# A change to a kernel

A Trainium2 kernel in raw Bass for eight cores. Each change is traced through the code before it is run; then its result is given, and at the end why.

## The inputs

From the reference program:

~~~python
D_MODEL = 1024
BATCH = 1
SEQ = 512
DEPTH = 1
RMS_EPS = 1e-6
N_MOD = 6
POOL_WINDOWS = (2, 4, 8, 16)
POOL_WIDTH = D_MODEL // 2
POOL_GROUP = POOL_WIDTH // len(POOL_WINDOWS)
MLA_HEADS = 8
QK_NOPE = D_MODEL // 16
QK_ROPE = D_MODEL // 32
V_HEAD = D_MODEL // 16
Q_LORA = D_MODEL // 4
KV_LORA = D_MODEL // 8
ROPE_THETA = 10000.0
Q_BLOCK = 128
MLA_WIDTH = MLA_HEADS * V_HEAD
IN_WIDTH = POOL_WIDTH + Q_LORA + KV_LORA + QK_ROPE + 2 * D_MODEL
PEER_HEADS = 8
PEER_KEYS = 128
PEER_EXPERTS = PEER_KEYS * PEER_KEYS
PEER_QUERY = 256
PEER_TOPK = 16
PEER_CHUNK = 128
kernel_name = "hybrid_pool_mla_peer_block"
_drawn_inputs = setup_inputs
def setup_inputs(seed: int = 0) -> dict:
    key = jax.random.key(seed)
    ks = jax.random.split(key, 24)
    L, D = DEPTH, D_MODEL
    def nrm(k, shape, scale):
        return jax.random.normal(k, shape, jnp.float32) * scale
    def gain(k, shape):
        return 1.0 + nrm(k, shape, 0.01)
    return {
        "x": nrm(ks[0], (BATCH, SEQ, D), 1.0),
        "c": nrm(ks[1], (BATCH, D), 1.0),
        "w_ada": nrm(ks[2], (L, D, N_MOD * D), 0.5 * D ** -0.5),
        "b_ada": nrm(ks[3], (L, N_MOD * D), 0.01),
        "g_pre1": gain(ks[4], (L, D)),
        "g_post1": gain(ks[5], (L, D)),
        "w_in": nrm(ks[6], (L, D, IN_WIDTH), D ** -0.5),
        "w_pool_group": nrm(ks[7], (L, len(POOL_WINDOWS), POOL_GROUP, POOL_GROUP), POOL_GROUP ** -0.5),
        "pool_scale": 1.0 + nrm(ks[8], (L, POOL_WIDTH), 0.1),
        "w_pool_o": nrm(ks[9], (L, POOL_WIDTH, D), POOL_WIDTH ** -0.5),
        "g_q_lat": gain(ks[10], (L, Q_LORA)),
        "w_q_up": nrm(ks[11], (L, Q_LORA, MLA_HEADS * (QK_NOPE + QK_ROPE)), Q_LORA ** -0.5),
        "g_kv_lat": gain(ks[12], (L, KV_LORA)),
        "w_kv_up": nrm(ks[13], (L, KV_LORA, MLA_HEADS * (QK_NOPE + V_HEAD)), KV_LORA ** -0.5),
        "w_mla_o": nrm(ks[14], (L, MLA_WIDTH, D), MLA_WIDTH ** -0.5),
        "w_out": nrm(ks[15], (L, D, D), D ** -0.5),
        "g_pre2": gain(ks[16], (L, D)),
        "g_post2": gain(ks[17], (L, D)),
        "w_query": nrm(ks[18], (L, D, PEER_HEADS * PEER_QUERY), D ** -0.5),
        "sub_keys1": nrm(ks[19], (L, PEER_HEADS, PEER_KEYS, PEER_QUERY // 2), (PEER_QUERY // 2) ** -0.5),
        "sub_keys2": nrm(ks[20], (L, PEER_HEADS, PEER_KEYS, PEER_QUERY // 2), (PEER_QUERY // 2) ** -0.5),
        "expert_u": nrm(ks[21], (L, PEER_EXPERTS, D), D ** -0.5),
        "expert_v": nrm(ks[22], (L, PEER_EXPERTS, D), 0.1),
    }
def setup_inputs(seed=0):
    import zlib
    import numpy as np
    out = dict(_drawn_inputs(seed))
    spreads = {}
    factors = {'g_pre1': 3.284, 'g_post1': 3.279, 'g_q_lat': 8.0, 'g_kv_lat': 6.67, 'g_post2': 8.0}
    for name, (base, spread) in spreads.items():
        noise = np.random.default_rng([zlib.crc32(name.encode()), seed]).standard_normal(out[name].shape)
        drawn = base * np.exp(spread * noise) if base else spread * noise
        out[name] = __import__('jax').numpy.asarray(drawn.astype(out[name].dtype))
    for name, factor in factors.items():
        out[name] = (out[name] * factor).astype(out[name].dtype)
    return out
~~~

## The kernel

This version passes the check below. Parts that the changes do not touch are left out, as marked.

~~~python
from contextlib import ExitStack
import concourse.bass as bass
from concourse import mybir
F32 = mybir.dt.float32
U32 = mybir.dt.uint32
ALU = mybir.AluOpType
ACT = mybir.ActivationFunctionType
AX_X = mybir.AxisListType.X
CORES = 8
P = 128
SEQ, D = 512, 1024
TOK = SEQ // CORES
ND = D // P
HALF = 512
POOL_G = 4
PAST = 16
WIN = PAST + TOK
Q_LORA, KV_LORA, ROPE = 256, 128, 32
KVR = KV_LORA + ROPE
LATW = KVR + Q_LORA
HEADS, NOPE, VH = 8, 64, 64
QK = NOPE + ROPE
PAIRS = HEADS // 2
KCH = SEQ // P
SM_SCALE = float(QK) ** -0.5
EPS = 1e-6
RH, TOPK, KEYS = 8, 16, 128
RPAIRS = RH // 2
SLOTS = RPAIRS * TOPK
NEG = -3.0e38
KH = 2
W_POOL = 0
W_GATE = W_POOL + KH
W_PO = W_GATE + 2 * 2 * KH
W_MO = W_PO + 2
W_OUT = W_MO + 2
W_QUERY = W_OUT + 2 * KH
N_W = W_QUERY + RPAIRS * KH
RING = 8
BLOCK = 4 * HALF
GAP = 128
SHIFT1, SCALE1, GATE1, SHIFT2, SCALE2, GATE2 = range(6)
CHUNKS = [(SCALE1, 0), (SHIFT1, 0), (SCALE1, 1), (SHIFT1, 1)]
CHUNKS += [(vec, half) for vec in (GATE1, SHIFT2, SCALE2, GATE2) for half in range(2)]
N_A = KH * len(CHUNKS)
A_ROWS = KH * 4
A_LAST = N_A - 2 * KH
STREAM = [("A", i) for i in range(A_ROWS)] + [("W", 0), ("W", 1)]
X_AFTER = (("A", 0), ("A", 3))
LAT_AFTER = (("A", 3), ("A", 5))
TABLES_AFTER = ("A", A_ROWS - 1)
# ... lines 52 to 58 left out
PLACE = {block: j for j, block in enumerate(STREAM)}
assert len(PLACE) == N_W + N_A
GAINS = (GATE1, SCALE2, GATE2)
ROWS_BANK = (4, 5, 4, 6)
GAIN_BANK = (7, None, 5, 1)
Q_AT = 192
NB = 8
TAIL = 3
FULL = SLOTS - TAIL
TAIL_ORDER = ((0, 0), (1, 0), (0, 1), (2, 0), (1, 1), (2, 1))
BUSY = 6
TAB = {}
TABW = 0
# ... lines 72 to 75 left out
KEEPW = 2 * P + TOPK
ROWW = SEQ + 3 * D
LATE_ADA = (6, 9, 12, 15)
assert len(LATE_ADA) == N_A - A_LAST
NWD = 4
def build(nc, xa_in, cg_in, b_ada, wstream, lat_w, tab_in, k_upT, row_in, keys, expert_uv, out):
    base = (nc.sbuf_base + 31) // 32 * 32
    ctx = ExitStack()
    with ctx:
        def sem(name):
            return ctx.enter_context(nc.semaphore(name))
        def at(name, kb, shape, dt=F32):
            return nc.alloc_sbuf_tensor_at(name, shape, dt, offset=base + int(kb * 1024))
        bank = [ctx.enter_context(nc.psum_tensor(f"bank{i}", [P, HALF], F32)) for i in range(8)]
# ... lines 90 to 140 left out
        SSZ, SSH, SSY, SPARE = 0, 1, 2, 3
        ring = at("ring", 101, [P, RING, 4, HALF])
        mod = at("mod", 165, [P, 6, D])
        sg = at("sg", 165, [P, 2, HALF])
# ... lines 145 to 150 left out
        ident = keep[:, 0:P]
        fold = keep[:, P:2 * P]
        iota = keep[:, 2 * P:KEEPW]
# ... lines 154 to 161 left out
        top_if = at("top_if", 74, [P, 2, TOPK])
        best_v = at("best_v", 74.125, [P, TOPK])
        best_c = at("best_c", 74.1875, [P, TOPK], U32)
        best_ab = at("best_ab", 74.25, [P, 2, TOPK], U32)
        best_abf = at("best_abf", 74.375, [P, 2, TOPK])
        picks = at("picks", 74.5, [P, 2, TOPK])
# ... lines 168 to 170 left out
        eidx = at("eidx", 75, [P, RPAIRS, TOPK], U32)
# ... lines 172 to 180 left out
        cand = at("cand", 96.5, [P, 2, TOPK, TOPK])
        qrow = at("qrow", 98.5, [P, 2 * KEYS])
        cand2 = at("cand2", 99.5, [P, TOPK * TOPK])
# ... lines 184 to 193 left out
        s_wused = sem("weight_block_used")
# ... lines 195 to 278 left out
        s_sc = sem("scores_ready")
        s_eidx = sem("experts_picked")
        s_bv = sem("picks_shifted")
        s_ge = sem("picks_exp")
# ... lines 283 to 292 left out
        s_chain = sem("dve_chain")
        halves = [slice(c * HALF, (c + 1) * HALF) for c in range(2)]
        tiles = [slice(e * TOK, (e + 1) * TOK) for e in range(2)]
        block = ctx.enter_context(nc.Block())
        def ring_ready(kind, b):
            j = PLACE[kind, b]
            return s_ring[j % RING], 16 * (j // RING + 1)
        def ring_slot(kind, b):
            return PLACE[kind, b] % RING
        def multiplied(b):
            return s_wused, b + 1
        @block.sync
        def _(sp):
            for j, (kind, b) in enumerate(STREAM):
                if j >= RING:
                    k0, b0 = STREAM[j - RING]
                    sp.wait_ge(s_ada if k0 == "A" else s_wused, b0 + 1)
                sp.dma_start(ring[:, j % RING, :, :], wstream[j, :, 0:BLOCK].rearrange("p (k n) -> p k n", k=4)
                             ).then_inc(s_ring[j % RING], 16)
                if (kind, b) in X_AFTER:
                    i = X_AFTER.index((kind, b))
                    c = (slice(0, 1), slice(1, KCH))[i]
                    sp.dma_start(xa[:, c, :, :], xa_in[:, c, :, :]).then_inc(s_x[i], 16)
                if (kind, b) in LAT_AFTER:
                    i = LAT_AFTER.index((kind, b))
                    k = slice(4 * i, 4 * i + 4)
                    sp.dma_start(latw[:, k, :], lat_w[:, k, :]).then_inc(s_lat_w[i], 16)
                if (kind, b) == TABLES_AFTER:
# ... lines 321 to 324 left out
                    sp.wait_ge(s_ctxp, 1)
                    sp.dma_start(key_sb[:], keys).then_inc(s_keys, 16)
            sp.wait_ge(s_fin, 1)
            sp.dma_start(out[:, 0:HALF // 2], h[:, 0:HALF // 2]).then_inc(s_out[0], 16)
            sp.wait_ge(s_out[0], 16)
            sp.wait_ge(s_out[1], 16)
        @block.gpsimd
        def _(pool):
            nc.gpsimd.memset(ones[:], 1.0).then_inc(s_ones, 1)
            pool.wait_ge(s_ones, 1)
            nc.gpsimd.affine_select(out=ident, in_=ones[:], pattern=[[-1, P]], compare_op=ALU.is_equal, fill=0.0, base=0,
                                    channel_multiplier=1).then_inc(s_ident, 1)
            nc.gpsimd.memset(mod[:, 2:6, :], 0.0).then_inc(s_zero_r, 1)
            nc.gpsimd.memset(eps[:], EPS).then_inc(s_eps, 1)
            pool.wait_ge(s_ident, 1)
            for e in range(2):
                nc.gpsimd.tensor_tensor(fold[:, tiles[e]], ident[:, tiles[0]], ident[:, tiles[1]], ALU.add).then_inc(s_fold, 1)
            nc.gpsimd.iota(iota, pattern=[[1, TOPK]], base=0, channel_multiplier=0, allow_small_or_imprecise_dtypes=True
                           ).then_inc(s_fold, 1)
            for k in range(1, 4):
                pool.wait_ge(s_sqx, k + 1)
                if k >= 2:
                    pool.wait_ge(s_sqs, k - 1)
                nc.gpsimd.tensor_tensor(sqx[:, 0, :], sqx[:, 0, :], sqx[:, k, :], ALU.add).then_inc(s_sqs, 1)
            for half in range(2):
                pool.wait_ge(s_modc, 2 * half + 2)
                for k in range(4 * half, 4 * half + 4):
                    nc.gpsimd.tensor_copy(shift_bc[:, k, :], mcol[:, 1, k:k + 1].to_broadcast([P, P])).then_inc(s_sbc, 1)
                if half == 0:
                    pool.wait_ge(s_sqd, 1)
                    pool.wait_ge(s_sqs, 3)
                    nc.gpsimd.tensor_tensor(sqx[:, 0, :], sqx[:, 0, :], sqx[:, 4, :], ALU.add).then_inc(s_sqs, 1)
            pool.wait_ge(s_tab, 16)
            pool.wait_ge(s_kvp, KCH)
            for i in range(2):
                nc.gpsimd.tensor_copy(wr[:, :, :, i * ROPE:(i + 1) * ROPE], wq[:, :, :, NOPE:QK]).then_inc(s_wr, 1)
            for n in range(FULL):
                p, k = divmod(n, TOPK)
                if k == 0:
                    pool.wait_ge(s_eidx, p + 1)
                if n >= NB:
                    pool.wait_ge(s_y, n - NB + 1)
                index = bass.IndirectOffsetOnAxis(ap=eidx[:, p, k:k + 1], axis=0)
                nc.gpsimd.indirect_dma_start(raw[:, n % NB].rearrange("p a d -> p (a d)"), None, expert_uv, index
                                             ).then_inc(s_got[n % NB], 16)
            pool.wait_ge(s_eidx, RPAIRS + 1)
            half_rows = expert_uv.rearrange("e (i d) -> (e i) d", i=2)
            for t, i in TAIL_ORDER:
                n = FULL + t
                if i == 0:
                    pool.wait_ge(s_y, n - NB + 1)
                index = bass.IndirectOffsetOnAxis(ap=last_idx[:, i, t:t + 1], axis=0)
                nc.gpsimd.indirect_dma_start(raw[:, n % NB, i, :], None, half_rows, index).then_inc(s_last[t][i], 16)
        @block.scalar
        def _(act):
            a = nc.scalar
            a.dma_start(cg_rows[:], cg_in).then_inc(s_c, 16)
            act.wait_ge(s_zero_c, 1)
            a.dma_start(mod[0:1, 0:2, :], b_ada[0:2, :].unsqueeze(0)).then_inc(s_bias, 16)
            act.wait_ge(s_csm, 1)
            a.activation(csm[:, 2, :], csm[:, 0, :], ACT.Sigmoid).then_inc(s_sig_c, 1)
            act.wait_ge(s_zero_r, 1)
            a.dma_start(mod[0:1, 2:6, :], b_ada[2:6, :].unsqueeze(0)).then_inc(s_bias_rows, 16)
            act.wait_ge(s_x[0], 16)
            a.activation(sqw[:], xa[:, 0, :, 0:WIN], ACT.Square).then_inc(s_sqw, 1)
            act.wait_ge(s_hT, 1)
            for e in range(2):
                a.activation(h[tiles[e], :], bank[5 + e][0:TOK, :], ACT.Copy).then_inc(s_h0, 1)
            act.wait_ge(s_var, 1)
            a.activation(rxw[:], rxw[:], ACT.Sqrt).then_inc(s_std, 1)
            act.wait_ge(s_x[1], 16)
            for k in range(ND):
                a.activation(sqx[:, k, :].rearrange("p (c n) -> p c n", c=KCH), xa[:, :, k, :], ACT.Square
                             ).then_inc(s_sqx, 1)
            for kh in range(KH):
                act.wait_ge(s_modc, 2 * kh + 1)
                if kh == 0:
                    act.wait_ge(s_xwn, 1)
                for k in range(4 * kh, 4 * kh + 4):
                    act.wait_ge(s_sqx, k + 1)
                    a.activation(xa[:, :, k, :], xa[:, :, k, :], ACT.Copy, scale=mcol[:, 0, k:k + 1]).then_inc(s_xs, 1)
            act.wait_ge(s_var, 2)
            a.activation(rrow[:], rrow[:], ACT.Sqrt).then_inc(s_std, 1)
            act.wait_ge(s_kvb, 1)
            a.activation(kvbias[:], bank[1][:, 0:KVR], ACT.Copy).then_inc(s_kvbias, 1)
# ... lines 410 to 444 left out
            for g in range(2):
                act.wait_ge(*multiplied(W_GATE + 4 * g + 3))
                a.activation(sg[:, g, :], bank[g][:], ACT.Sigmoid).then_inc(s_sg, 1)
            act.wait_ge(s_mtr, 1)
            a.activation(mT[:], bank[1][:].rearrange("p (k e t) -> p k e t", k=4, e=2), ACT.Copy).then_inc(s_mT, 1)
            def squares(rows, col):
                a.activation(junk[:], rows, ACT.Square, accum_out=stat[:, col:col + 1]).then_inc(s_sq, 1)
            def sqrt_table():
                a.activation(stat[:, SPARE:SPARE + 1], eps[:], ACT.Sqrt)
            def root(col, n):
                act.wait_ge(s_ss, n)
                a.activation(stat[:, col:col + 1], bank[7][:, 0:1], ACT.Sqrt, bias=eps[:], scale=1.0 / D
                             ).then_inc(s_std, 1)
            act.wait_ge(s_eps, 1)
            sqrt_table()
            act.wait_ge(*multiplied(W_OUT + 3))
            squares(bank[2][:], SSZ)
            root(SSZ, 1)
# ... lines 463 to 468 left out
            def query(p):
                act.wait_ge(*multiplied(W_QUERY + KH * p + 1))
                if p:
                    act.wait_ge(s_qtr, p)
                a.activation(qrow[:], bank[2 + p % 2][:, 0:2 * KEYS], ACT.Copy).then_inc(s_qrow, 1)
                act.wait_ge(s_qtr, p + 1)
                if p:
# ... lines 476 to 478 left out
                act.wait_ge(s_scr, p + 1)
                a.activation(sc[:, p, :, :], bank[5][:, 0:2 * KEYS].rearrange("p (s k) -> p s k", s=2), ACT.Copy
                             ).then_inc(s_sc, 1)
            def picks_exp(p):
                act.wait_ge(s_bv, p + 1)
                a.activation(gexp[:, 1, :], gexp[:, 0, :], ACT.Exp).then_inc(s_ge, 1)
            query(0)
            for e in range(2):
                act.wait_ge(s_dupp, e + 1)
                a.activation(xn2d[:, e, :], bank[6 if e == 0 else 1][:], ACT.Copy).then_inc(s_dup, 1)
            query(1)
            picks_exp(0)
            query(2)
            query(3)
            for n in range(SLOTS):
                p, k = divmod(n, TOPK)
                col = slice(n, n + 1)
                act.wait_ge(s_dot, n + 1)
                a.activation(gel[:, col], actv[:, col], ACT.Gelu_apprx_tanh).then_inc(s_gelu, 1)
# ... lines 498 to 515 left out
        def _(dve):
            v = nc.vector
            count = [0]
            def link(ins):
                count[0] += 1
                ins.then_inc(s_chain, 1)
                dve.wait_ge(s_chain, count[0])
            def scaled(o, rows, r, g):
                return v.scalar_tensor_tensor(o, rows, r, g, ALU.mult, ALU.mult)
            def mean(o, sums, n):
                v.tensor_scalar(o, sums, 1.0 / n, EPS, ALU.mult, ALU.add).then_inc(s_var, 1)
            def ada_block(i):
                q, kh = divmod(i, KH)
                vec, half = CHUNKS[q]
                m = mod[:, vec, halves[half]]
                dve.wait_ge(*ring_ready("A", i))
                for k in range(4):
                    last = v.scalar_tensor_tensor(m, ring[:, ring_slot("A", i), k, :],
                                                  csm[:, 2, 4 * kh + k:4 * kh + k + 1], m, ALU.mult, ALU.add)
                    if k < 3:
                        link(last)
                last.then_inc(s_ada, 1)
                dve.wait_ge(s_ada, i + 1)
            def ada_columns(q):
                dve.wait_ge(s_adc, q + 1)
                vec, half = CHUNKS[q]
                cols = slice(4 * half, 4 * half + 4)
                if vec == SCALE1:
                    v.scalar_tensor_tensor(mcol[:, 0, cols], bank[7][:, 0:4], 1.0, csm[:, 1, cols], ALU.add, ALU.mult
                                           ).then_inc(s_modc, 1)
                else:
                    v.tensor_copy(mcol[:, 1, cols], bank[7][:, 0:4]).then_inc(s_modc, 1)
            def ada_rows(vec):
                n = (GATE1, SHIFT2, SCALE2, GATE2).index(vec)
                dve.wait_ge(s_adp, n + 1)
                m, s = mod[:, vec, 0:HALF], bank[ROWS_BANK[n]][:]
                if vec == SHIFT2:
                    last = v.tensor_copy(m, s)
                else:
                    link(v.tensor_copy(m, bank[GAIN_BANK[n]][:]))
                    last = v.scalar_tensor_tensor(m, s, 1.0 if vec == SCALE2 else 0.0, m, ALU.add, ALU.mult)
                last.then_inc(s_mod, 1)
# ... lines 558 to 560 left out
            dve.wait_ge(s_sig_c, 1)
            link(v.tensor_tensor(csm[:, 2, :], csm[:, 0, :], csm[:, 2, :], ALU.mult))
            dve.wait_ge(s_bias, 16)
            ada_block(0)
# ... lines 565 to 568 left out
            dve.wait_ge(s_std, 1)
            link(v.reciprocal(rxw[:], rxw[:]))
            v.tensor_tensor(xw[:], xa[:, 0, :, 0:WIN], rxw[:].unsqueeze(1).to_broadcast([P, ND, WIN]), ALU.mult
                            ).then_inc(s_xwn, 1)
            dve.wait_ge(s_xwn, 1)
            ada_columns(0)
            ada_block(3)
            def normed(k):
                v.tensor_scalar(xw[:, k, :], xw[:, k, :], mcol[:, 0, k:k + 1], mcol[:, 1, k:k + 1],
                                ALU.mult, ALU.add).then_inc(s_xn, 1)
            for half in range(2):
                if half:
                    dve.wait_ge(s_sqx, ND)
                    for k in range(5, ND):
                        last = v.tensor_tensor(sqx[:, 4, :], sqx[:, 4, :], sqx[:, k, :], ALU.add)
                        if k < ND - 1:
                            link(last)
                    last.then_inc(s_sqd, 1)
                    ada_block(4)
# ... lines 588 to 597 left out
            dve.wait_ge(s_std, 2)
            link(v.reciprocal(rrow[:], rrow[:]))
            dve.wait_ge(s_qp, 1)
            for i in range(2):
# ... lines 602 to 604 left out
            for i in range(KCH):
                dve.wait_ge(s_kvp, i + 1)
                v.scalar_tensor_tensor(lat[:, i, :], bank[2 + i][:, 0:KVR], rrow[:, i:i + 1], kvbias[:],
                                       ALU.mult, ALU.add).then_inc(s_lat, 1)
            dve.wait_ge(s_tab, 16)
            dve.wait_ge(s_qsum, 1)
# ... lines 611 to 613 left out
            HR = ROPE // 2
            kr = [lat[:, :, KV_LORA + i * HR:KV_LORA + (i + 1) * HR] for i in range(2)]
            dve.wait_ge(s_lat, KCH)
            for i in range(2):
                v.tensor_tensor(rtmp[:, 0, :, i, :], kr[i], rope_k_sb[:, 0], ALU.mult)
                last = v.tensor_tensor(rtmp[:, 1, :, i, :], kr[1 - i], rope_k_sb[:, 1], ALU.mult)
            link(last)
            dve.wait_ge(s_std, 4)
            v.reciprocal(kss[:], kss[:])
            link(v.reciprocal(rq[:], rq[:]))
            for i in range(2):
                last = scaled(qlT[:, i, :], qlT[:, i, :], gq[:, i:i + 1], rq[:])
# ... lines 626 to 628 left out
            last.then_inc(s_kvr, 1)
            for i, (places, op) in enumerate(((slice(4, 8, 3), ALU.subtract), (slice(5, 7), ALU.add))):
                two = [rtmp[:, t, :, i, :].unsqueeze(2).to_broadcast([P, KCH, 2, HR]) for t in range(2)]
                last = v.tensor_tensor(kr4[:, :, places, :], two[0], two[1], op)
            last.then_inc(s_kr4, 1)
# ... lines 634 to 637 left out
            v.scalar_tensor_tensor(qh[rot[0]:rot[1]], bank[4][rot[0]:rot[1], :].rearrange("p (h t) -> p h t", h=HEADS),
                                   SM_SCALE, rope_q_sb[rot[0]:rot[1], :].unsqueeze(1).to_broadcast([P - NOPE, HEADS, TOK]),
                                   ALU.mult, ALU.mult).then_inc(s_qrot, 1)
            dve.wait_ge(s_krtr, 1)
            v.tensor_copy(krT[NOPE:P, :], bank[3][NOPE:P, :]).then_inc(s_krT, 1)
            ada_block(9)
            ada_block(10)
            dve.wait_ge(s_keypos, 1)
            link(v.tensor_scalar(mask[:], bank[7][:], place, -1e30, ALU.is_gt, ALU.mult))
            ada_block(11)
            for p in range(PAIRS):
                dve.wait_ge(s_att, p + 1)
                link(v.tensor_tensor(bank[2 + p][:], bank[2 + p][:], mask[:], ALU.add))
                v.tensor_reduce(nmax[:, p:p + 1], bank[2 + p][:], AX_X, ALU.max, negate=True).then_inc(s_max, 1)
            for p in range(PAIRS):
                dve.wait_ge(s_exp, p + 1)
                link(v.reciprocal(rinv[:, p:p + 1], rsum[:, p:p + 1]))
                v.tensor_scalar(pr[:, p, :], pr[:, p, :], rinv[:, p:p + 1], None, ALU.mult).then_inc(s_pn, 1)
            for p in (1, 3):
                dve.wait_ge(s_ptr, p + 1)
                v.tensor_copy(prT[:, :, p, :], bank[2 + p][:].rearrange("p (c t) -> p c t", c=KCH)).then_inc(s_ptd, 1)
            dve.wait_ge(s_band, 1)
            v.tensor_copy(mx[:], bank[6][:, 0:POOL_G * TOK].rearrange("p (g t) -> p g t", g=POOL_G)).then_inc(s_mx, 1)
            ada_block(12)
            dve.wait_ge(s_op, 1)
            v.tensor_copy(oT[:], bank[6][:, 0:PAIRS * TOK].rearrange("p (k t) -> p k t", k=PAIRS)).then_inc(s_oT, 1)
            ada_block(13)
            ada_block(14)
            ada_rows(GATE1)
            ada_block(15)
            ada_block(16)
            ada_rows(SHIFT2)
            for i in range(17, A_LAST):
                ada_block(i)
            dve.wait_ge(*multiplied(W_PO + 1))
            dve.wait_ge(s_sg, 2)
            v.tensor_tensor(sg[:, 0, :], bank[2][:], sg[:, 0, :], ALU.mult).then_inc(s_ma, 1)
            ada_rows(SCALE2)
            dve.wait_ge(*multiplied(W_MO + 1))
            link(v.tensor_tensor(sg[:, 1, :], bank[3][:], sg[:, 1, :], ALU.mult))
            dve.wait_ge(s_ma, 1)
            v.tensor_tensor(sg[:, 0, :], sg[:, 0, :], sg[:, 1, :], ALU.add).then_inc(s_mg, 1)
            dve.wait_ge(s_mod, 2)
            def rstd_rows(col, n):
                r = stat[:, col:col + 1]
                dve.wait_ge(s_std, n)
                link(v.reciprocal(r, r))
                return r
            link(scaled(xn2[:], bank[2][:], rstd_rows(SSZ, 5), mod[:, GATE1, 0:HALF]))
            dve.wait_ge(s_h0, 2)
            v.tensor_tensor(h[:], h[:], xn2[:], ALU.add).then_inc(s_h1, 1)
            dve.wait_ge(s_h1, 1)
            dve.wait_ge(s_mod, 3)
            link(scaled(xn2[:], h[:], rstd_rows(SSH, 6), mod[:, SCALE2, 0:HALF]))
            v.tensor_tensor(xn2[:], xn2[:], mod[:, SHIFT2, 0:HALF], ALU.add).then_inc(s_xn2, 1)
            def top16(pieces):
                for vals, idx, src, rest in pieces:
                    last = v.max(vals[:, 0:8], src)
                link(last)
                for vals, idx, src, rest in pieces:
                    v.max_index(idx[:, 0:8], vals[:, 0:8], src)
                    last = v.match_replace(rest, vals[:, 0:8], src, NEG)
                link(last)
                for vals, idx, src, rest in pieces:
                    last = v.max(vals[:, 8:16], rest)
                link(last)
                for vals, idx, src, rest in pieces:
                    last = v.max_index(idx[:, 8:16], vals[:, 8:16], rest)
                link(last)
            def spread(t, dim):
                return t.unsqueeze(dim).to_broadcast([P, TOPK, TOPK])
            def spread2(t, dim):
                return t.unsqueeze(dim).to_broadcast([P, 2, TOPK, TOPK])
            def route(p):
                dve.wait_ge(s_sc, p + 1)
                top16([(top_v[:, s, :], top_i[:, s, :], sc[:, p, s, :], sc2[:, s, :]) for s in range(2)])
                v.tensor_copy(top_if[:], top_i[:])
                sums = cand[:, 0, :, :]
                link(v.tensor_tensor(sums, spread(top_v[:, 0, :], 2), spread(top_v[:, 1, :], 1), ALU.add))
                top16([(best_v, best_c, sums.rearrange("p a b -> p (a b)"), cand2[:])])
                if p:
                    dve.wait_ge(s_ge, p)
                v.tensor_tensor(gexp[:, 0, :], best_v[:], best_v[:, 0:1].to_broadcast([P, TOPK]), ALU.subtract
                                ).then_inc(s_bv, 1)
                v.tensor_scalar(best_ab[:, 0, :], best_c[:], 4, None, ALU.logical_shift_right)
                link(v.tensor_scalar(best_ab[:, 1, :], best_c[:], TOPK - 1, None, ALU.bitwise_and))
                link(v.tensor_copy(best_abf[:], best_ab[:]))
                for s in range(2):
                    last = v.tensor_tensor(cand[:, s], spread(best_abf[:, s, :], 2), spread(iota, 1), ALU.is_equal)
                link(last)
                for s in range(2):
                    last = v.tensor_tensor(cand[:, s], cand[:, s], spread(top_if[:, s, :], 1), ALU.mult)
                link(last)
                link(v.tensor_reduce(picks[:].rearrange("p s k -> p (s k)"), cand[:].rearrange("p s k a -> p (s k) a"),
                                     AX_X, ALU.add))
                v.scalar_tensor_tensor(eidx[:, p, :], picks[:, 0, :], float(KEYS), picks[:, 1, :], ALU.mult, ALU.add
                                       ).then_inc(s_eidx, 1)
                if p == RPAIRS - 1:
                    dve.wait_ge(s_eidx, RPAIRS)
                    last_picks = eidx[:, p, TOPK - TAIL:TOPK]
                    v.tensor_scalar(last_idx[:, 0, :], last_picks, 2.0, None, ALU.mult)
                    v.tensor_scalar(last_idx[:, 1, :], last_picks, 2.0, 1.0, ALU.mult, ALU.add).then_inc(s_eidx, 1)
            def gates(p):
                dve.wait_ge(s_ge, p + 1)
                link(v.tensor_reduce(gsum[:, 0:1], gexp[:, 1, :], AX_X, ALU.add))
                link(v.reciprocal(gsum[:, 1:2], gsum[:, 0:1]))
                if p >= 2:
                    dve.wait_ge(s_wg, TOPK * (p - 1))
                v.tensor_scalar(gate[:, p % 2, :], gexp[:, 1, :], gsum[:, 1:2], None, ALU.mult).then_inc(s_gate, 1)
            route(0)
            gates(0)
            dve.wait_ge(s_dup, 2)
            for n in range(SLOTS):
                p, k = divmod(n, TOPK)
                dve.wait_ge(*((s_got[n % NB], 16 * (n // NB + 1)) if n < FULL else (s_last[n - FULL][0], 16)))
                v.scalar_tensor_tensor(raw[:, n % NB, 0, :], raw[:, n % NB, 0, :], 1.0,
                                       xn2d[:].rearrange("p e n -> p (e n)"), ALU.mult, ALU.mult,
                                       accum_out=actv[:, n:n + 1]).then_inc(s_dot, 1)
                if n in LATE_ADA:
                    ada_block(A_LAST + LATE_ADA.index(n))
                if n == LATE_ADA[-1] + 4:
                    ada_rows(GATE2)
                if k == 2 and p + 1 < RPAIRS:
                    route(p + 1)
                if k == 5 and p + 1 < RPAIRS:
                    gates(p + 1)
            dve.wait_ge(s_mod, 4)
            dve.wait_ge(s_sq, 3)
            v.tensor_tensor(xn2[:], bank[0][:], mod[:, GATE2, 0:HALF], ALU.mult)
            r = rstd_rows(SSY, 7)
            for i in range(2):
                cols = slice(i * HALF // 2, (i + 1) * HALF // 2)
                v.scalar_tensor_tensor(h[:, cols], xn2[:, cols], r, h[:, cols], ALU.mult, ALU.add).then_inc(s_fin, 1)
        @block.tensor
        def _(pe):
            def matmul(o, l, r, first, last):
                return nc.tensor.matmul(o, l, r, start=bool(first), stop=bool(last))
            def weights(b):
                pe.wait_ge(*ring_ready("W", b))
                return ring[:, ring_slot("W", b), :, :]
            pe.wait_ge(s_ident, 1)
            pe.wait_ge(s_c, 16)
            nc.tensor.transpose(bank[7][:, 0:2 * ND], cg_rows[:], keep[0:2 * ND, 0:2 * ND]).then_inc(s_ctr, 1)
            pe.wait_ge(s_x[0], 16)
            for k in range(ND):
                e, j = divmod(k, 4)
                last = nc.tensor.transpose(bank[5 + e][0:TOK, j * P:(j + 1) * P], xa[:, 0, k, PAST:WIN], ident)
            last.then_inc(s_hT, 1)
            pe.wait_ge(s_sqw, 1)
# ... lines 787 to 789 left out
            def ada_sum_columns(q):
                pe.wait_ge(s_ada, KH * (q + 1))
                if q:
                    pe.wait_ge(s_modc, q)
                else:
                    pe.wait_ge(s_csm, 1)
                vec, half = CHUNKS[q]
                for k in range(4):
                    col = half * HALF + k * P
                    last = matmul(bank[7][:, k:k + 1], mod[:, vec, col:col + P], ones[:, 0:1], True, True)
                last.then_inc(s_adc, 1)
            def ada_sum_rows(n):
                vec = (GATE1, SHIFT2, SCALE2, GATE2)[n]
                pe.wait_ge(s_ada, A_ROWS + 4 * (n + 1))
                if GAIN_BANK[n]:
                    pe.wait_ge(s_rows, 16)
                    for e in range(2):
                        matmul(bank[GAIN_BANK[n]][tiles[e], :], ones[0:1, 0:TOK], gains[:, GAINS.index(vec), halves[e]],
                               True, True)
                for e in range(2):
                    last = matmul(bank[ROWS_BANK[n]][tiles[e], :], ones[:, 0:TOK], mod[:, vec, halves[e]], True, True)
                last.then_inc(s_adp, 1)
            def beside(o, l, r, clears, last):
                return nc.tensor.matmul(o, l, r, start=bool(clears), stop=bool(last), skip_group_check=True)
            def latents(k):
                pe.wait_ge(s_xs, k + 1)
                for i in range(KCH):
                    last = beside(bank[2 + i][:, 0:KVR], xa[:, i, k, :], latw[:, k, 0:KVR], k == 0, k == ND - 1)
                    if k == ND - 1:
                        last.then_inc(s_kvp, 1)
            def q_latents(k):
                pe.wait_ge(s_xn, k + 1)
                for i in range(2):
                    last = beside(bank[2 + i][:, Q_AT:Q_AT + TOK], latw[:, k, KVR + i * P:KVR + (i + 1) * P],
                                  xw[:, k, PAST:WIN], False, k == ND - 1)
                if k == ND - 1:
                    last.then_inc(s_qp, 1)
            def kv_bias(k):
                pe.wait_ge(s_sbc, k + 1)
                last = matmul(bank[1][:, 0:KVR], shift_bc[:, k, :], latw[:, k, 0:KVR], k == 0, k == ND - 1)
                if k == ND - 1:
                    last.then_inc(s_kvb, 1)
# ... lines 832 to 843 left out
            for i in range(KCH):
                last = matmul(bank[0][:, i:i + 1], sqx[:, 0, i * P:(i + 1) * P], ones[:, 0:1], True, True)
            last.then_inc(s_rss, 1)
            ada_sum_columns(3)
            for k in range(4, 8):
                q_latents(k)
                kv_bias(k)
            def packed(lhsT, b, o, k0, first, final):
                w = [weights(b), weights(b + 1)]
                for j in range(4):
                    for e in range(2):
                        last = matmul(o[tiles[e], :], lhsT(k0 + j), w[e][:, j, :], first and j == 0, final and j == 3)
                        if j == 3:
                            last.then_inc(s_wused, 1)
            def gate_half(g, kh):
                if kh == 0:
                    pe.wait_ge(*((s_var, 2) if g == 0 else (s_kvbias, 1)))
                packed(lambda k: xw[:, k, PAST:WIN], W_GATE + 4 * g + 2 * kh, bank[g], 4 * kh, kh == 0, kh == 1)
            pe.wait_ge(s_modc, 4)
            pe.wait_ge(s_qsq, 1)
# ... lines 864 to 866 left out
            def pool_half(kh):
                w = weights(W_POOL + kh)
                for j in range(4):
                    last = matmul(bank[6][0:WIN, :], xw[:, 4 * kh + j, :], w[:, j, :], kh + j == 0, kh and j == 3)
                last.then_inc(s_wused, 1)
# ... lines 872 to 876 left out
            for hd in range(HEADS):
                cols = slice(hd * TOK, (hd + 1) * TOK)
                for k in range(2):
                    matmul(bank[4][0:NOPE, cols], wq[:, k, hd, 0:NOPE], qlT[:, k, :], k == 0, k == 1)
# ... lines 881 to 884 left out
            for i in range(KCH):
                last = nc.tensor.transpose(bank[2][:, i * P:(i + 1) * P], kvr[:, i, :], ident)
            last.then_inc(s_kvtr, 1)
            pe.wait_ge(s_kr4, 1)
            for i in range(KCH):
                last = nc.tensor.transpose(bank[3][:, i * P:(i + 1) * P], kr4[:, i].rearrange("p a b -> p (a b)"), ident)
            last.then_inc(s_krtr, 1)
            pool_half(1)
            pe.wait_ge(s_wk, 16)
            pe.wait_ge(s_QT, 1)
            for hd in range(HEADS):
                last = matmul(bank[5][:, hd * TOK:(hd + 1) * TOK], wkT[:, hd, :], qh[0:NOPE, hd, :], True, True)
            last.then_inc(s_qap, 1)
            pe.wait_ge(s_rows, 16)
            pe.wait_ge(s_var, 4)
            matmul(bank[7][:], ones[0:1, :], token, True, True).then_inc(s_keypos, 1)
            def score_rope(p, first, final):
                return matmul(bank[2 + p][:], qh[NOPE:P, 2 * p:2 * p + 2, :], krT[NOPE:P, :], first, final)
            def score_latent(p, first, final):
                return matmul(bank[2 + p][:], qa[:, 2 * p:2 * p + 2, :], kvT[:], first, final)
            pe.wait_ge(s_qrot, 1)
            pe.wait_ge(s_kvT, 1)
            pe.wait_ge(s_krT, 1)
            for p in range(3):
                score_rope(p, True, False)
            gate_half(0, 0)
            pe.wait_ge(s_qa, 1)
            for p in range(3):
                score_latent(p, False, True).then_inc(s_att, 1)
            score_rope(3, True, False)
            score_latent(3, False, True).then_inc(s_att, 1)
            gate_half(0, 1)
            for p in range(PAIRS):
                pe.wait_ge(s_pn, p + 1)
                for c in range(KCH):
                    last = nc.tensor.transpose(bank[2 + p][:, c * P:(c + 1) * P], pr[:, p, c * P:(c + 1) * P], ident)
                last.then_inc(s_ptr, 1)
            pe.wait_ge(s_xps, 1)
            for g in range(POOL_G):
                last = matmul(bank[6][:, g * TOK:(g + 1) * TOK], xpool[:, g * P:(g + 1) * P], band[0:WIN, g, :], True, True)
            last.then_inc(s_band, 1)
            pe.wait_ge(s_pta, 2)
            pe.wait_ge(s_ptd, 2)
            for c in range(KCH):
                last = matmul(bank[7][:], kvr[:, c, :], prT[:, c, :, :], c == 0, c == KCH - 1)
            last.then_inc(s_ctxp, 1)
            pe.wait_ge(s_mx, 1)
            for g in range(POOL_G):
                last = matmul(bank[6][:, (POOL_G + g) * TOK:(POOL_G + g + 1) * TOK], wgr[:, g, :], mx[:, g, :], True, True)
            last.then_inc(s_yp, 1)
            pe.wait_ge(s_ctx, 1)
            pe.wait_ge(s_ypT, 1)
            for hd in range(HEADS):
                last = matmul(bank[6][hd % 2 * VH:(hd % 2 + 1) * VH, (hd // 2) * TOK:(hd // 2 + 1) * TOK], wv[:, hd, :],
                              ctxT[:, hd, :], True, True)
            last.then_inc(s_op, 1)
            gate_half(1, 0)
            ada_sum_rows(0)
            gate_half(1, 1)
            ada_sum_rows(1)
            packed(lambda k: ypT[:, k, :], W_PO, bank[2], 0, True, True)
            pe.wait_ge(s_mod, 2)
            ada_sum_rows(2)
            pe.wait_ge(s_oT, 1)
            packed(lambda k: oT[:, k, :], W_MO, bank[3], 0, True, True)
            def turn(rows, o, n, signal):
                for k in range(n):
                    last = nc.tensor.transpose(o[:, k * P:(k + 1) * P], rows[:, k * P:(k + 1) * P], ident)
                last.then_inc(signal, 1)
            pe.wait_ge(s_mg, 1)
            turn(sg[:, 0, :], bank[1], 4, s_mtr)
            pe.wait_ge(s_mT, 1)
            for kh in range(KH):
                packed(lambda k: mT[:, k % 4, k // 4, :], W_OUT + 2 * kh, bank[2], 4 * kh, kh == 0, kh == 1)
            def fold_squares(col, n):
                pe.wait_ge(s_sq, n)
                matmul(bank[7][:, 0:1], fold, stat[:, col:col + 1], True, True).then_inc(s_ss, 1)
            fold_squares(SSZ, 1)
            fold_squares(SSH, 2)
            pe.wait_ge(s_xn2, 1)
            turn(xn2[:], bank[3], 4, s_xtr)
            pe.wait_ge(s_xT, 1)
            for p in range(RPAIRS):
                if p >= 2:
                    pe.wait_ge(s_qrow, p - 1)
                for kh in range(KH):
                    w = weights(W_QUERY + KH * p + kh)
                    for j in range(4):
                        for e in range(2):
                            last = matmul(bank[2 + p % 2][tiles[e], 0:2 * KEYS], xn2T[:, j, kh, :],
                                          w[:, j, e * 2 * KEYS:(e + 1) * 2 * KEYS], kh + j == 0, kh and j == 3)
                    last.then_inc(s_wused, 1)
                pe.wait_ge(s_qrow, p + 1)
                if p:
                    pe.wait_ge(s_qT, p)
                else:
                    pe.wait_ge(s_mod, 3)
                turn(qrow, bank[4], 2, s_qtr)
                pe.wait_ge(s_qT, p + 1)
                if p:
                    pe.wait_ge(s_sc, p)
                else:
                    pe.wait_ge(s_keys, 16)
                for s in range(2):
                    for e in range(2):
                        last = matmul(bank[5][tiles[e], s * KEYS:(s + 1) * KEYS], qT[:, s, e, :],
                                      key_sb[:, s * RH + 2 * p + e, :], True, True)
                last.then_inc(s_scr, 1)
                if p == 0:
                    for e in range(2):
                        matmul(bank[6 if e == 0 else 1][:], fold[tiles[e], :], xn2[tiles[e], :], True, True
                               ).then_inc(s_dupp, 1)
            def expert(n):
                pe.wait_ge(s_wd, n + 1)
                pe.wait_ge(*((s_got[n % NB], 16 * (n // NB + 1)) if n < FULL else (s_last[n - FULL][1], 16)))
                for e in range(2):
                    last = matmul(bank[0][tiles[e], :], wd[:, n % NWD, :], raw[:, n % NB, 1, halves[e]],
                                  n == 0, n == SLOTS - 1)
                last.then_inc(s_y, 1)
            for n in range(SLOTS):
                expert(n)
                if FULL - BUSY <= n < FULL:
                    matmul(bank[2][:], ones[:], xn2d[:, 0, :], True, True)
                if n == LATE_ADA[-1] + 2:
                    ada_sum_rows(3)
            fold_squares(SSY, 3)
def kernel(**inputs):
# ... lines 1012 to 1016 left out
    def blocks(w):
        rows, cols = w.shape
        b = w.reshape(rows // HALF, 4, P, cols // HALF, HALF).transpose(3, 0, 2, 1, 4)
        return b.reshape(cols // HALF, rows // HALF, P, 4 * HALF)
    w_in = a["w_in"][0]
    KV0 = HALF + Q_LORA
    KR0 = KV0 + KV_LORA
    G0 = KR0 + ROPE
    def stream():
# ... lines 1026 to 1035 left out
        for j, (kind, i) in enumerate(STREAM):
            placed[j, :, 0:BLOCK] = (modulation if kind == "A" else weights)[i]
        return placed
    def chunks(w):
        return w.reshape(-1, P, w.shape[-1]).transpose(1, 0, 2)
    lat_w = chunks(np.concatenate([w_in[:, KV0:G0], w_in[:, HALF:KV0]], -1))
    qu = a["w_q_up"][0].reshape(Q_LORA, HEADS, QK)
    q_up = qu.reshape(2, P, HEADS, QK).transpose(1, 0, 2, 3)
    kvu = a["w_kv_up"][0].reshape(KV_LORA, HEADS, NOPE + VH)
    inv = f(1) / (f(10000.0) ** (np.arange(0, ROPE, 2, dtype=f) / f(ROPE)))
    ang = np.arange(SEQ, dtype=f)[:, None] * inv[None, :].astype(f)
    cos, sin = np.cos(ang).astype(f), np.sin(ang).astype(f)
    rope_q = np.concatenate([cos, cos, sin, -sin], 1)
    def band(first):
        b = np.zeros((WIN, POOL_G, TOK), f)
        for g, w in enumerate((2, 4, 8, 16)):
            for t in range(TOK):
                n = min(first + t + 1, w)
                b[PAST + t - n + 1:PAST + t + 1, g, t] = f(1) / f(n)
                b[PAST + t, g, t] -= f(1)
        return b
    x = a["x"][0]
    k12 = np.concatenate([a["sub_keys1"][0], a["sub_keys2"][0]], axis=0)
# ... lines 1059 to 1072 left out
    def own(core):
        first = core * TOK
        mine = slice(first, first + TOK)
        window = np.arange(first - PAST, first + TOK) if first else np.concatenate([TOK + np.arange(PAST), np.arange(TOK)])
        order = np.concatenate([window, np.setdiff1d(np.arange(SEQ), window)])
        pos = first + np.arange(P) % TOK
        mixed = {
            **tables, "rope_k": np.stack([t[order].reshape(KCH, P, ROPE // 2).transpose(1, 0, 2) for t in (cos, sin)], 1),
            "band": np.pad(band(first), ((0, P - WIN), (0, 0), (0, 0))),
            "rope_q": np.pad(rope_q[mine].T, ((NOPE, 0), (0, 0))),
            "place": pos[:, None].astype(f),
        }
        return {
            "xa": x[order].reshape(KCH, P, ND, P).transpose(3, 0, 2, 1),
            "row": np.concatenate([order.astype(f)[None, :], a["g_post1"], a["g_pre2"], a["g_post2"]], 1),
            "tab": np.concatenate([mixed[name].reshape(P, -1) for name in TAB], 1),
        }
    shared = {k: np.ascontiguousarray(v) for k, v in shared.items()}
    in_maps = []
    for core in range(CORES):
# ... lines 1093 to 1097 left out
    for name in names:
        v = in_maps[0][f"in_{name}"]
        args.append(nc.dram_tensor(f"in_{name}", v.shape, mybir.dt.from_np(v.dtype), kind="ExternalInput").ap())
    args.append(nc.dram_tensor("out_0", (P, HALF), F32, kind="ExternalOutput").ap())
# ... lines 1102 to 1106 left out
~~~

## The check

Each version is built for the chip and then run in the instruction-level simulator with its race detector on. The run must end, and the outputs must be finite and agree with the reference within bounds. A version can fail by a data race, a semaphore race, a deadlock, NaN or inf, wrong values, a read of memory that it has not written, or a refusal by the build. The simulator fills memory that was never written with NaN and refuses most reads of bytes that still belong to an earlier tile. The race detector takes semaphore waits and drains, with what follows from them, as order. Queue order serves between TensorE's matmuls and transposes, except in the row-tile case below; on another engine it does not order a compute instruction's write after an earlier compute instruction's read, whatever the distance. It also counts as data races, when nothing orders them, two engines on one PSUM bank and 32-partition quadrant, reads included; two matmuls from different row tiles of one tiling mode into one bank and quadrant; and two Pool instructions in which different Q7 cores both read or both write the same 16 partitions, the cores being counted from each operand's start partition. A wait on an engine's compute instruction covers its earlier compute instructions. Most reads of SBUF or PSUM bytes last written under another tensor's name are refused, padding included.

## Change 1, to the kernel above

~~~diff
--- before.py
+++ after.py
@@ -361,13 +361,15 @@
             for n in range(FULL):
                 p, k = divmod(n, TOPK)
                 if k == 0:
-                    pool.wait_ge(s_eidx, p + 1)
+                    pool.wait_ge(s_eidx, p + 2 if p else 1)
+                elif n == TOPK // 2:
+                    pool.wait_ge(s_eidx, 2)
                 if n >= NB:
                     pool.wait_ge(s_y, n - NB + 1)
                 index = bass.IndirectOffsetOnAxis(ap=eidx[:, p, k:k + 1], axis=0)
                 nc.gpsimd.indirect_dma_start(raw[:, n % NB].rearrange("p a d -> p (a d)"), None, expert_uv, index
                                              ).then_inc(s_got[n % NB], 16)
-            pool.wait_ge(s_eidx, RPAIRS + 1)
+            pool.wait_ge(s_eidx, RPAIRS + 2)
             half_rows = expert_uv.rearrange("e (i d) -> (e i) d", i=2)
             for t, i in TAIL_ORDER:
                 n = FULL + t
@@ -690,7 +692,7 @@
             dve.wait_ge(s_mod, 3)
             link(scaled(xn2[:], h[:], rstd_rows(SSH, 6), mod[:, SCALE2, 0:HALF]))
             v.tensor_tensor(xn2[:], xn2[:], mod[:, SHIFT2, 0:HALF], ALU.add).then_inc(s_xn2, 1)
-            def top16(pieces):
+            def top16(pieces, between=None):
                 for vals, idx, src, rest in pieces:
                     last = v.max(vals[:, 0:8], src)
                 link(last)
@@ -698,6 +700,8 @@
                     v.max_index(idx[:, 0:8], vals[:, 0:8], src)
                     last = v.match_replace(rest, vals[:, 0:8], src, NEG)
                 link(last)
+                if between:
+                    between()
                 for vals, idx, src, rest in pieces:
                     last = v.max(vals[:, 8:16], rest)
                 link(last)
@@ -714,26 +718,34 @@
                 v.tensor_copy(top_if[:], top_i[:])
                 sums = cand[:, 0, :, :]
                 link(v.tensor_tensor(sums, spread(top_v[:, 0, :], 2), spread(top_v[:, 1, :], 1), ALU.add))
-                top16([(best_v, best_c, sums.rearrange("p a b -> p (a b)"), cand2[:])])
+                def decode(k0, k1):
+                    n = slice(k0, k1)
+                    w = k1 - k0
+                    def wide(t, dim):
+                        return t.unsqueeze(dim).to_broadcast([P, w, TOPK])
+                    v.tensor_scalar(best_ab[:, 0, n], best_c[:, n], 4, None, ALU.logical_shift_right)
+                    link(v.tensor_scalar(best_ab[:, 1, n], best_c[:, n], TOPK - 1, None, ALU.bitwise_and))
+                    link(v.tensor_copy(best_abf[:, :, n], best_ab[:, :, n]))
+                    for s in range(2):
+                        last = v.tensor_tensor(cand[:, s, n], wide(best_abf[:, s, n], 2), wide(iota, 1), ALU.is_equal)
+                    link(last)
+                    for s in range(2):
+                        last = v.tensor_tensor(cand[:, s, n], cand[:, s, n], wide(top_if[:, s, :], 1), ALU.mult)
+                    link(last)
+                    for s in range(2):
+                        last = v.tensor_reduce(picks[:, s, n], cand[:, s, n], AX_X, ALU.add)
+                    link(last)
+                    v.scalar_tensor_tensor(eidx[:, p, n], picks[:, 0, n], float(KEYS), picks[:, 1, n], ALU.mult, ALU.add
+                                           ).then_inc(s_eidx, 1)
+                top16([(best_v, best_c, sums.rearrange("p a b -> p (a b)"), cand2[:])],
+                      between=(lambda: decode(0, TOPK // 2)) if p == 0 else None)
                 if p:
                     dve.wait_ge(s_ge, p)
                 v.tensor_tensor(gexp[:, 0, :], best_v[:], best_v[:, 0:1].to_broadcast([P, TOPK]), ALU.subtract
                                 ).then_inc(s_bv, 1)
-                v.tensor_scalar(best_ab[:, 0, :], best_c[:], 4, None, ALU.logical_shift_right)
-                link(v.tensor_scalar(best_ab[:, 1, :], best_c[:], TOPK - 1, None, ALU.bitwise_and))
-                link(v.tensor_copy(best_abf[:], best_ab[:]))
-                for s in range(2):
-                    last = v.tensor_tensor(cand[:, s], spread(best_abf[:, s, :], 2), spread(iota, 1), ALU.is_equal)
-                link(last)
-                for s in range(2):
-                    last = v.tensor_tensor(cand[:, s], cand[:, s], spread(top_if[:, s, :], 1), ALU.mult)
-                link(last)
-                link(v.tensor_reduce(picks[:].rearrange("p s k -> p (s k)"), cand[:].rearrange("p s k a -> p (s k) a"),
-                                     AX_X, ALU.add))
-                v.scalar_tensor_tensor(eidx[:, p, :], picks[:, 0, :], float(KEYS), picks[:, 1, :], ALU.mult, ALU.add
-                                       ).then_inc(s_eidx, 1)
+                decode(TOPK // 2 if p == 0 else 0, TOPK)
                 if p == RPAIRS - 1:
-                    dve.wait_ge(s_eidx, RPAIRS)
+                    dve.wait_ge(s_eidx, RPAIRS + 1)
                     last_picks = eidx[:, p, TOPK - TAIL:TOPK]
                     v.tensor_scalar(last_idx[:, 0, :], last_picks, 2.0, None, ALU.mult)
                     v.tensor_scalar(last_idx[:, 1, :], last_picks, 2.0, 1.0, ALU.mult, ALU.add).then_inc(s_eidx, 1)
@@ -959,8 +971,13 @@
             def fold_squares(col, n):
                 pe.wait_ge(s_sq, n)
                 matmul(bank[7][:, 0:1], fold, stat[:, col:col + 1], True, True).then_inc(s_ss, 1)
+            def idle(n):
+                for _ in range(n):
+                    matmul(bank[6][:], ident, sg[:, 0, :], True, True)
             fold_squares(SSZ, 1)
+            idle(4)
             fold_squares(SSH, 2)
+            idle(3)
             pe.wait_ge(s_xn2, 1)
             turn(xn2[:], bank[3], 4, s_xtr)
             pe.wait_ge(s_xT, 1)
~~~

### Trace

1. Hunks in order.
   - Pool gather loop: the `s_eidx` thresholds change to `p + 2 if p else 1`, with 2 at n = 8.
   - Pool tail: the threshold becomes `RPAIRS + 2`.
   - `top16`: a `between` callback runs after the first eight values are replaced.
   - `route`: the index decoding becomes `decode(k0, k1)`. It touches `best_ab`, `best_abf`, `cand`, `picks`, `eidx` and `s_eidx`, and is split in two for p = 0. The DVE wait becomes `RPAIRS + 1`.
   - TensorE: `idle(4)` and `idle(3)` write `bank[6]` from `ident` and `sg[:, 0, :]`, with no semaphore.

2. `s_eidx` count. Route 0 calls `decode(0, 8)`, then `decode(8, 16)`, giving values 1 and 2. Routes 1, 2 and 3 give 3, 4 and 5. The `last_idx` instruction gives 6.
   - Pool at n = 0 waits for 1, at n = 8 for 2, at n = 16 (p = 1) for 3, at n = 32 for 4 and at n = 48 for 5.
   - The last full gather is n = 60, since FULL = 61. The tail then waits for 6.
   - DVE in route 3 waits for 5, which its own preceding `decode(0, 16)` supplies.
   Every threshold equals the value that first makes its columns complete.

3. Could two increments of `s_eidx` arrive out of order? All six are on DVE. The first is unlinked, but `link(last)` after `v.max(vals[:, 8:16], rest)` waits on a later DVE instruction, and that wait covers the first. The other route increments have many links between them, and the sixth follows the wait for 5. No wait can be met by the wrong increment.

4. `elif n == TOPK // 2` is tested only when k is not 0. n = 8 has p = 0 and k = 8, so the branch runs. Gathers 0 to 7 read `eidx[:, 0, k]` for k in 0..7, written by the first decode. Gather 8 reads column 8 after value 2. While gathers 0 to 7 run, DVE writes only columns 8 to 15, which are disjoint bytes.

5. Does the early decode destroy `sums`, which is `cand[:, 0]`? In the first decode, `cand[:, 0, 0:8]` is overwritten by the `is_equal` instruction. `sums` is read by `v.max`, `v.max_index` and `v.match_replace`, all ahead of the `link(last)` on `match_replace`. That wait covers the earlier two. The remaining `v.max(vals[:, 8:16], rest)` and its `max_index` use `rest`, which is `cand2[:]`. So `sums` is dead when `between()` runs.

6. Inputs of the early decode. `best_c[:, 0:8]` comes from `max_index(idx[:, 0:8], ...)`, covered by the same link. `top_if` is written by an unlinked copy, but the linked add after it covers it. `iota` belongs to earlier setup and was already read here before the change. No column from 8 to 15 is read yet.

7. Shapes for w = 8.
   - `best_ab[:, 0, n]` is [P, 8], and `best_abf[:, :, n]` is [P, 2, 8].
   - `cand[:, s, n]` is [P, 8, 16].
   - `wide(best_abf[:, s, n], 2)` gives [P, 8, 16]; `wide(iota, 1)` and `wide(top_if[:, s, :], 1)` give [P, 8, 16].
   - The reduce takes [P, 8, 16] to `picks[:, s, n]`, [P, 8].
   - With w = 16 the shapes are [P, 16, 16] and [P, 16].
   All of it is Vector work in SBUF on the full partition range, so no pair of inputs starts in different quadrants. Two per-s reductions replace one reduction over (s k), with the same sums.

8. Same-engine hazards inside `decode`. The Trainium skill page on VectorE warns that the DRAIN emitted after every DVE op does not make a same-engine read-after-write safe, so each edge needs a wait or an explicit drain.
   - The two `tensor_scalar` results are covered by the link on the second; the copy is linked.
   - The loops of `is_equal`, `mult` and `tensor_reduce` each link their second instruction, which covers the first.
   - The final `scalar_tensor_tensor` is unlinked and reads `picks[:, :, 0:8]`; the second decode writes `picks[:, :, 8:16]`. Route 1 rewrites columns 0 to 7 only after many links.

9. Second decode of route 0. `best_c[:, 8:16]` is linked at the end of `top16`. `cand[:, 0, 8:16]` still holds sums, whose readers finished in step 5, and `cand[:, 1, 8:16]` is written before it is read. The subtraction into `gexp` reads only `best_v`, which neither decode touches. For routes 1 to 3, `between` is None and `decode(0, 16)` stands where the old code stood.

10. Do the gathers, now starting earlier, meet an older user of `raw`? Its address is in a part left out. Between the first and second decode DVE takes no wait on another engine: only its own links, and for p = 0 no `s_ge` wait. The earlier signal therefore carries the same cross-engine history. What it loses is DVE's own work on `cand`, `cand2`, `best_*` and `picks`. Route 1 uses those same buffers while gathers are in flight, so overlap with `raw` would already be a race in the version that passes.

11. `idle` operands. `ident` is [P, 128] and `sg[:, 0, :]` is [P, 512], both F32 in SBUF; the output is one full bank of 512 fp32. All are legal for TensorE. `sg[:, 0, :]` was last written under that name by the add that signals `s_mg`, and PE waited `s_mg` before `turn`. It is at 165 KB, sharing bytes with `mod[:, 0]` (SHIFT1), whose `ada_block` calls belong to the early chunks; the late ones write GATE2, row 5.

12. Does another tensor reuse 165 to 167 KB while `idle` reads? DVE writes `xn2` and ACT writes `junk` about then. Their placement is in lines left out, so an alias cannot be checked. The printed `xn2`, `h`, `mT` and `raw` uses show no name at that offset other than `mod` and `sg`.

13. Is `bank[6]` free? Its readers before this point are:
   - the `mx` copy, awaited by `s_mx`;
   - the `ypT` path, awaited by `s_ypT` (its reader is left out);
   - the DVE `oT` copy, awaited by `s_oT` before `packed(... W_MO ...)`.
   All are on PE's queue ahead of `idle`. Meanwhile the printed DVE and ACT code reads banks 2 and 7, not 6.

14. Later users of `bank[6]`. The `s_dupp` matmul at p = 0 writes it with 64-row operands. PE first waits `s_xT`, which follows `turn(xn2[:], bank[3], ...)` and its `s_xtr`; that signal covers the idle matmuls. The dup matmul starts with `True`, clearing the bits, so the idle values cannot be added. ACT reads the bank only after `s_dupp`. `ada_sum_rows(3)` is far later and also starts fresh.

15. New waiting cycles: `idle` waits on nothing and signals nothing. DVE gains no wait on another engine, and Pool's waits are each served by DVE before it needs the gathers behind them. No cycle forms.

16. Weighing. The early overwrite of `cand[:, 0, 0:8]` is closed by the link on `match_replace` and by `rest` being `cand2`. The riskiest new access is the `idle` read of `sg[:, 0, :]` with the write to `bank[6]`; the waits on `s_mg` and `s_oT` close it as far as printed lines show. The remaining doubt is a hidden tensor over `sg`. The forecast is a pass.

Verdict before the run: it passes the check (chance of passing: 80 in 100).

### Result

The version passed the check. It also gave the right result on a Trainium2 chip.

## Why change 1 passed

A near version failed with a data race:

~~~text
RaceCondition: Single-core race (core 0)
READ(ring_90) without proper synchronization with prior op WRITE(ring_90) that updates block_loaded5 to 96, but this READ only waited on block_loaded5 >= 80. The prior op is SDMA packets on HWDGE queue of SP (qSPDynamicHW) engines 0,1,2,3,4,5,6,7,8,9,10,11,12,13,14,15 (#53 on engine 0).
Prior Instruction I-222 :  SP DMACopy wait:S[weight_block_used]>=18 out=[dt.float32@ring_90_set+10240:[[16384, 128], [1, 2048]]] in=[dt.float32@in_wstream_set+12533760:[[2176, 128], [1, 2048]]] queue=qSPDynamicHW mode=Copy oob_is_err=True cce_op=AluOpType.bypass single_packet=False ant_dge_precooked=True  update:S[block_loaded5]+=16
[cut]
~~~

From that version to this one:

~~~diff
--- before.py
+++ after.py
@@ -974,5 +974,5 @@
             def idle(n):
                 for _ in range(n):
-                    matmul(bank[6][:], ident, ring[:, ring_slot("W", W_OUT + 3), 0, :], True, True)
+                    matmul(bank[6][:], ident, sg[:, 0, :], True, True)
             fold_squares(SSZ, 1)
             idle(4)
~~~

The easiest place to break was the unsignalled `idle` matmuls, which read an operand while other queues run on.

In the near version they read `ring[:, ring_slot("W", W_OUT + 3), 0, :]`. By the code, W_OUT + 3 is weight block 17, and its last multiplication raises `s_wused` to 18. The message fits: SP's DMA waits for `weight_block_used`>=18, then writes ring offset 10240 = slot 5 (2048 elements each). Its source offset 12533760 is stream block 45, and it raises `block_loaded5` to 96. The reader had waited only for 80, block 37's load. The rule comes from the code and the message: once `s_wused` passes 17, SP may refill the slot, and a later read of it by TensorE with no wait that covers the refill has no order against that DMA. The printed part of the message does not name the reading instruction, but the two versions differ in that one line and the version without the ring read passed, so the reader is an `idle` matmul.

`sg[:, 0, :]` is no ring slot. Its last printed writer is the DVE add that signals `s_mg`; TensorE runs `pe.wait_ge(s_mg, 1)` before `turn`, and no later writer is printed.

`bank[6]` is freed by the waits up to `s_oT`. In the early decode, `sums` is dead after the linked `match_replace`, since later steps read `cand2`.

The trace in hindsight. Steps 11 and 13 decided it: the operand behind `s_mg`, the bank behind `s_oT`. Step 4 is false in "DVE writes only columns 8 to 15": `route(1)` starts after the dot of n = 2, which needs gathers 0 to 2 alone, so DVE may write `eidx[:, 1, :]` while gathers 3 to 7 are in flight. Those bytes are disjoint too, so its conclusion stands. The end of step 6 holds for `best_c` alone: the early decode reads all 16 columns of `top_if` and `iota`, which are complete by then. Step 10 leaves `gexp` out of the DVE work that now follows the first signal; route 1 writes it too, so the argument is the same. Step 13's list of `bank[6]` readers is short: ACT's copy of `bank[5 + e]` into `h` reads it for e = 1, and the reader of the `pool_half` result is left out. The first is ordered through `s_sg` and `s_mg`, since ACT signals `s_sg` after that copy, so the bank is still free of it.

Steps 10 and 12 rested on left-out addresses, of `raw`, `xn2` and `junk`, and step 13 on the left-out reader behind `s_ypT`. The result shows no unordered access to `sg` or to these buffers in the simulator; the reported chip run was also right.

To carry over. When filler matmuls are added, check who may next write their operand: a ring slot whose use count has already been signalled may be refilled, while a buffer with no later writer, read after a wait on its last one, is safe.
